# A change to a kernel

A Trainium2 kernel in Tile. Each change is traced through the code before it is run; then its result is given, and at the end why.

## The inputs

From the reference program:

~~~python
D_MODEL = 1024
BATCH = 1
SEQ = 2048
DEPTH = 1
HEAD_DIM = 64
ATT_GROUPS = ((128, 1), (512, 4), (2048, 16))
HEADS_PER_GROUP = 4
N_ATT_HEADS = HEADS_PER_GROUP * len(ATT_GROUPS)
ATT_WIDTH = N_ATT_HEADS * HEAD_DIM
ATT_MERGED = HEADS_PER_GROUP * HEAD_DIM
BLK = 128
POOL_WINDOWS = (2, 4, 8, 16)
POOL_GROUP_WIDTH = 3 * D_MODEL // 16
POOL_WIDTH = POOL_GROUP_WIDTH * len(POOL_WINDOWS)
D_FF = 4 * D_MODEL
N_IN = 3 * ATT_WIDTH + POOL_WIDTH + 2 * D_MODEL
NORM_EPS = 1e-6
ALIBI_MAX_BIAS = 8.0
kernel_name = "hybrid_dilated_attn_pool_gated_block"
_drawn_inputs = setup_inputs
def setup_inputs(seed: int = 0) -> dict:
    key = jax.random.key(seed)
    ks = jax.random.split(key, 12)
    f32 = jnp.float32
    def nrm(k, shape, fan_in):
        return jax.random.normal(k, shape, f32) * (fan_in ** -0.5)
    def gain(k, shape):
        return 1.0 + 0.02 * jax.random.normal(k, shape, f32)
    return {
        "x": jax.random.normal(ks[0], (BATCH, SEQ, D_MODEL), f32),
        "norm_mix_g": gain(ks[1], (DEPTH, D_MODEL)),
        "w_in": nrm(ks[2], (DEPTH, D_MODEL, N_IN), D_MODEL),
        "w_att_out": nrm(ks[3], (DEPTH, ATT_MERGED, D_MODEL), ATT_MERGED),
        "w_pool_grp": nrm(ks[4], (DEPTH, len(POOL_WINDOWS), POOL_GROUP_WIDTH, POOL_GROUP_WIDTH),
                          POOL_GROUP_WIDTH),
        "pool_scale": 1.0 + 0.1 * jax.random.normal(ks[5], (DEPTH, POOL_WIDTH), f32),
        "w_pool_out": nrm(ks[6], (DEPTH, POOL_WIDTH, D_MODEL), POOL_WIDTH),
        "w_out": nrm(ks[7], (DEPTH, D_MODEL, D_MODEL), D_MODEL),
        "norm_mlp_g": gain(ks[8], (DEPTH, D_MODEL)),
        "w_mlp_in": nrm(ks[9], (DEPTH, D_MODEL, D_FF), D_MODEL),
        "w_mlp_out": nrm(ks[10], (DEPTH, D_FF, D_MODEL), D_FF),
        "norm_final_g": gain(ks[11], (D_MODEL,)),
    }
def setup_inputs(seed=0):
    import zlib
    import numpy as np
    out = dict(_drawn_inputs(seed))
    spreads = {}
    factors = {'norm_mix_g': 4.755, 'norm_mlp_g': 9.392, 'norm_final_g': 8.002}
    for name, (base, spread) in spreads.items():
        noise = np.random.default_rng([zlib.crc32(name.encode()), seed]).standard_normal(out[name].shape)
        drawn = base * np.exp(spread * noise) if base else spread * noise
        out[name] = __import__('jax').numpy.asarray(drawn.astype(out[name].dtype))
    for name, factor in factors.items():
        out[name] = (out[name] * factor).astype(out[name].dtype)
    return out
~~~

## The kernel

This version passes the check below. Parts that the changes do not touch are left out, as marked.

~~~python
import math
from contextlib import ExitStack
import concourse.bass as bass
import concourse.tile as tile
from concourse import mybir
from concourse.masks import make_identity
from concourse._compat import with_exitstack
F32 = mybir.dt.float32
F32R = mybir.dt.float32r
AF = mybir.ActivationFunctionType
ALU = mybir.AluOpType
AX = mybir.AxisListType
PSUM = bass.MemoryType.PSUM
DRAM = bass.MemoryType.DRAM
P = 128
D = 1024
KD = D // P
SEQ = 2048
C = 512
NCH = SEQ // C
DFF = 4096
HD = 64
HPG = 4
NHEADS = 12
POOL_W = 768
EPS = 1e-6
MASKED = -1.0e30
SLOPES = [2.0 ** (-8.0 * (i + 1) / NHEADS) for i in range(NHEADS)]
DIL = (1, 4, 16)
POOL_SEGS = (
# ... lines 31 to 36 left out
)
H0 = 16
@with_exitstack
def trunk_kernel(ctx: ExitStack, tc, xt, w_qk, w_v, w_pz, w_grp, w_gates, w_att, w_pool, w_o, w_1, w_2, cols, out):
    nc = tc.nc
    const = ctx.enter_context(tc.tile_pool(name="const", bufs=1))
    dram = ctx.enter_context(tc.tile_pool(name="dram", bufs=1, space=DRAM))
    w_pzg_d = dram.tile([POOL_W // P, P, KD * P], F32, name="w_pzg_d")
    v_d = [dram.tile([SEQ, HPG * HD], F32, name=f"v_d{g}") for g in (1, 2)]
    o2_d = dram.tile([P, 2, SEQ], F32, name="o2_d")
    wts_d = dram.tile([NCH, 3, HPG, C], F32, name="wts_d")
    a_d = dram.tile([NCH, P, 2, C], F32, name="a_d")
    p_d = dram.tile([NCH, 6, P, C], F32, name="p_d")
    h_d = dram.tile([KD, P, SEQ], F32, name="h_d")
    ident = const.tile([P, P], F32, name="ident")
    make_identity(nc, ident)
    ones = const.tile([P, P], F32, name="ones")
    nc.vector.memset(ones, 1.0)
    colt = const.tile([P, 3 * KD + POOL_W // P], F32, name="colt")
    nc.sync.dma_start(colt, cols)
    g_mix, g_mlp, g_fin = colt[:, 0:KD], colt[:, KD:2 * KD], colt[:, 2 * KD:3 * KD]
    pscale = colt[:, 3 * KD:]
    steps = const.tile([P, 2 * P], F32, name="steps")
    nc.gpsimd.iota(steps, pattern=[[1, 2 * P]], base=-P, channel_multiplier=-1,
                   allow_small_or_imprecise_dtypes=True)
    nc.gpsimd.affine_select(steps, steps, pattern=[[-1, 2 * P]], compare_op=ALU.is_ge, fill=MASKED,
                            base=P, channel_multiplier=1)
    nc.gpsimd.affine_select(steps, steps, pattern=[[1, 2 * P]], compare_op=ALU.is_ge, fill=MASKED,
                            base=0, channel_multiplier=-1)
    inv_cnt = const.tile([P, 6, H0], F32, name="inv_cnt")
    nc.gpsimd.iota(inv_cnt, pattern=[[0, 6], [1, H0]], base=1, channel_multiplier=0,
                   allow_small_or_imprecise_dtypes=True)
    for i, segs in enumerate(POOL_SEGS):
        for p0, p1, w in segs:
            nc.vector.tensor_scalar_min(inv_cnt[p0:p1, i, :], inv_cnt[p0:p1, i, :], float(w))
    nc.vector.reciprocal(inv_cnt, inv_cnt)
    rstd = const.tile([P, SEQ], F32, name="rstd")
    rstd_col = const.tile([P, SEQ // P], F32, name="rstd_col")
    eps = const.tile([P, 1], F32, name="eps")
    nc.vector.memset(eps, EPS)
    negm2 = const.tile([P, 16 * HPG], F32, name="negm2")
    l2 = const.tile([P, 16 * HPG], F32, name="l2")
    io = ctx.enter_context(tc.tile_pool(name="io", bufs=1, reuse_waits="tile"))
    def pool_of(stack, name, **kw):
        return stack.enter_context(tc.tile_pool(name=name, bufs=1, reuse_waits="tile", **kw))
    def split_load(src, n, key, pool=None, tag="w", bufs=4, lo_on=None):
        raw = io.tile([P, n], F32, name=f"raw_{key}", tag="raw", bufs=3)
        nc.sync.dma_start(raw, src)
        hi = (pool or io).tile([P, n], F32R, name=f"hi_{key}", tag=tag + "hi", bufs=bufs)
        lo = (pool or io).tile([P, n], F32R, name=f"lo_{key}", tag=tag + "lo", bufs=bufs)
        nc.scalar.copy(hi, raw)
        (lo_on or nc.vector).tensor_sub(lo, raw, hi.bitcast(F32))
        return hi, lo
    def mm3(ps, terms):
        n = len(terms)
        for i, (lh, ll, rh, rl) in enumerate(terms):
            nc.tensor.matmul(ps, lh, rh, start=(i == 0), stop=False)
            nc.tensor.matmul(ps, lh, rl, start=False, stop=False)
            nc.tensor.matmul(ps, ll, rh, start=False, stop=(i == n - 1))
    def mm3_chunk(ps, w, u):
        (wh, wl), (uh, ul) = w, u
        mm3(ps, [(wh[:, k * P:(k + 1) * P], wl[:, k * P:(k + 1) * P], uh[k], ul[k]) for k in range(len(uh))])
    def ssq_to_rstd(pool, ps, ssq, dst, key, tags=("rs_v", "rs_y", "rs_t"), bufs=None):
        n = ssq.shape[-1]
        nc.tensor.matmul(ps, ones, ssq, start=True, stop=True)
        y = pool.tile([P, n], F32, name=f"y_{key}", tag=tags[0], bufs=bufs)
        nc.scalar.activation(y, ps, AF.Ln, scale=1.0 / D, bias=eps)
        nc.scalar.activation(y, y, AF.Exp, scale=-0.5)
        v = pool.tile([P, n], F32, name=f"var_{key}", tag=tags[1], bufs=bufs)
        nc.vector.tensor_scalar(v, ps, 1.0 / D, EPS, op0=ALU.mult, op1=ALU.add)
        t = pool.tile([P, n], F32, name=f"t_{key}", tag=tags[2], bufs=bufs)
        nc.vector.tensor_mul(t, y, y)
        nc.vector.tensor_mul(t, t, v)
        nc.vector.tensor_scalar(t, t, -0.5, 1.5, op0=ALU.mult, op1=ALU.add)
        nc.vector.tensor_mul(dst, y, t)
    def load_piece(src, key):
        t = io.tile([P, C], F32, name=f"x_{key}", tag="xk", bufs=4)
        nc.sync.dma_start(t, src)
        return t
    def load_x(c, k, key):
        return load_piece(xt[c, :, k, :], f"{key}_{k}")
    def normed(src, gain, rs, hi, lo, key, lo_on=None):
        u = io.tile([P, C], F32, name=f"u_{key}", tag="xu", bufs=2)
        nc.vector.scalar_tensor_tensor(u, src, gain, rs, op0=ALU.mult, op1=ALU.mult)
        nc.scalar.copy(hi, u)
        (lo_on or nc.vector).tensor_sub(lo, u, hi.bitcast(F32))
    xs = ExitStack()
    xpool = pool_of(xs, "xpool")
    def x_pair(key):
        return (xpool.tile([P, C], F32R, name=f"xh_{key}", tag="xh", bufs=9),
                xpool.tile([P, C], F32R, name=f"xl_{key}", tag="xl", bufs=8))
    def norm_x(c, key):
        his, los = [], []
        for k in range(KD):
            hi, lo = x_pair(f"{key}_{k}")
            normed(load_x(c, k, key), g_mix[:, k:k + 1], rstd[:, c * C:(c + 1) * C], hi, lo, f"{key}_{k}")
            his.append(hi)
            los.append(lo)
        return his, los
    def gained_x(c, key, ssq=None, pool=None):
        his, los = [], []
        for k in range(KD):
# ... lines 139 to 143 left out
            if ssq is not None:
                if k == 0:
                    nc.scalar.square(ssq, xk)
                else:
                    sq = pool.tile([P, C], F32, name=f"sq_{key}_{k}", tag="sq", bufs=2)
# ... lines 149 to 157 left out
    def ps_a1(key):
        return ps1.tile([P, C], F32, name=f"mm1_{key}", tag="mm1", bufs=8)
    folds = ExitStack()
    fold = pool_of(folds, "fold")
    for half in range(2):
        grp = fold.tile([96, 2, 2, 192], F32, name=f"grp{half}", tag="grp", bufs=2)
        nc.sync.dma_start(grp, w_grp[half])
        for quarter in range(4):
            wz = fold.tile([96, 2, 2, 256], F32, name=f"wz{half}_{quarter}", tag="wz", bufs=4)
            nc.sync.dma_start(wz, w_pz[half, quarter])
            for k in (2 * quarter, 2 * quarter + 1):
# ... lines 169 to 173 left out
                ev = fold.tile([P, 3, P], F32, name=f"pzg{half}_{k}", tag="pzg", bufs=6)
# ... lines 175 to 183 left out
    q2 = [g2pool.tile([P, 16, P], F32, name=f"q2_{hp}") for hp in range(2)]
    k2 = [g2pool.tile([P, 16, P], F32, name=f"k2_{hp}") for hp in range(2)]
    with ExitStack() as st:
        a1 = pool_of(st, "a1")
        wqk, wv = [], []
        for c in range(NCH):
            cs = slice(c * C, (c + 1) * C)
            ssq = a1.tile([P, C], F32, name=f"ssq{c}", tag="ssq", bufs=2)
# ... lines 192 to 221 left out
            for t in range(4):
                vt = a1.tile([P, 256], F32, name=f"v2n_{c}_{t}", tag="v2n", bufs=3)
# ... lines 224 to 231 left out
    def ps_mm(key):
        return psum.tile([P, C], F32, name=f"mm_{key}", tag="mm", bufs=3)
    def attn_block(g, q, ks, vs, negm, l, col, o_dst, key):
        nb = len(ks)
        W = nb * P
        st = steps[:, 2 * P - W:]
        ps_s = psum.tile([P, 2, C], F32, name=f"s_{key}", tag="s")
# ... lines 239 to 244 left out
        s = att.tile([P, HPG, 2 * P], F32, name=f"sb_{key}", tag="s", bufs=2)
# ... lines 246 to 253 left out
        ps_t = psum.tile([P, nb, C], F32, name=f"t_{key}", tag="t")
# ... lines 255 to 257 left out
        pt = att.tile([P, 2, C], F32, name=f"pt_{key}", tag="pt", bufs=2)
        nc.scalar.copy(pt[:, :nb], ps_t)
        ps_o = psum.tile([P, 2, P], F32, name=f"o_{key}", tag="o")
# ... lines 261 to 269 left out
    o2 = o2pool.tile([P, 2, SEQ], F32, name="o2")
    v2r = v_d[1].rearrange("(i r) c -> r i c", r=16)
    def attn_g2(r):
        v2 = o2pool.tile([P, 256], F32, name=f"v2_{r}", tag="v2", bufs=4)
        nc.sync.dma_start(v2, v2r[r])
        attn_block(2, [q2[hp][:, r, :] for hp in range(2)], [[k2[hp][:, r, :] for hp in range(2)]], [v2],
                   negm2, l2, r * HPG, o2.rearrange("p h (i r) -> p h r i", r=16)[:, :, r, :], f"g2_{r}")
    with ExitStack() as st:
        a2 = pool_of(st, "a2")
        zext = [a2.tile([P, H0 + C], F32, name=f"zext{n}") for n in range(6)]
        for n in range(6):
            nc.vector.memset(zext[n][:, :H0], 0.0)
        for c in range(NCH):
            u = gained_x(c, f"a2_{c}")
            for n in range(6):
# ... lines 285 to 294 left out
                pf = a2.tile([P, C], F32, name=f"pf_{c}_{n}", tag="pf", bufs=3)
# ... lines 296 to 298 left out
                while w < wmax:
                    rows = slice(min(p0 for p0, _, ww in POOL_SEGS[n] if ww > w), P)
                    s = a2.tile([P, H0 + C], F32, name=f"sum_{c}_{n}_{w}", tag="psum", bufs=2)
# ... lines 302 to 323 left out
    for c in range(NCH):
        u = xh, xl = norm_x(c, f"a3_{c}")
        ot, negm, ll = {}, {}, {}
        for g in (1, 0):
            qk = []
            for i in range(4):
# ... lines 330 to 332 left out
                t = a3p.tile([P, C], F32, name=f"qk_{c}_{g}_{i}", tag=f"q{g}" if i < 2 else f"k{g}",
# ... lines 334 to 342 left out
            for t in range(4):
# ... lines 344 to 347 left out
                vt = a3p.tile([P, 256], F32, name=f"v{g}n_{c}_{t}", tag=f"vn{g}", bufs=3 if g else 6)
# ... lines 349 to 353 left out
            if g:
                for r in range(4):
                    vt = a3p.tile([P, 256], F32, name=f"v1_{c}_{r}", tag="v1", bufs=9)
# ... lines 357 to 359 left out
            ot[g] = mg.tile([P, 2, C], F32, name=f"ot_{c}_{g}", tag=f"ot{g}", bufs=1)
            negm[g] = mg.tile([P, 4 * HPG], F32, name=f"negm_{c}_{g}", tag=f"negm{g}", bufs=2)
            ll[g] = mg.tile([P, 4 * HPG], F32, name=f"l_{c}_{g}", tag=f"l{g}", bufs=2)
# ... lines 363 to 381 left out
        nm = mg.tile([HPG, 3, C], F32, name=f"nm_{c}", tag="nm")
        lr = mg.tile([HPG, 3, C], F32, name=f"lr_{c}", tag="lr")
        for g in range(3):
            ps = psum.tile([HPG, 2, C], F32, name=f"row_{c}_{g}", tag="s")
# ... lines 386 to 399 left out
        mn = mg.tile([HPG, C], F32, name=f"mn_{c}", tag="mn")
# ... lines 401 to 410 left out
        o2c = mg.tile([P, 2, C], F32, name=f"o2c_{c}", tag="o2c")
        nc.sync.dma_start(o2c, o2_d[:, :, c * C:(c + 1) * C])
        af = mg.tile([P, 2, C], F32, name=f"af_{c}", tag="af")
        for g in range(3):
            for hp in range(2):
                wb = mg.tile([P, C], F32, name=f"wb_{c}_{g}_{hp}", tag="wb", bufs=3)
# ... lines 417 to 430 left out
    with ExitStack() as st:
        bp = pool_of(st, "b")
        psb = pool_of(st, "psb", space=PSUM)
        stats = []
        def b_stats():
            sc, sv = stats.pop()
            ssq_to_rstd(bp, ps_b(f"st{sc}"), sv, rstd[:, sc * C:(sc + 1) * C], f"h{sc}", ("sig", "mt", "sig"), 2)
        def ps_b(key):
            return psb.tile([P, C], F32, name=f"mmb_{key}", tag="mmb", bufs=8)
        def gate(c, br, e, u):
            w = split_load(w_gates[(1 - br) * KD + e], D, f"bg_{c}_{br}_{e}")
            ps = ps_b(f"bg_{c}_{br}_{e}")
            mm3_chunk(ps, w, u)
            return ps
        def pair(what, c, srcs):
            his, los = [], []
            for n, src in enumerate(srcs):
                t = load_piece(src, f"{what}_{c}_{n}")
                hi = bp.tile([P, C], F32R, name=f"{what}h_{c}_{n}", tag=what + "h", bufs=len(srcs))
                lo = bp.tile([P, C], F32R, name=f"{what}l_{c}_{n}", tag=what + "l", bufs=len(srcs))
                nc.scalar.copy(hi, t)
                nc.vector.tensor_sub(lo, t, hi.bitcast(F32))
                his.append(hi)
                los.append(lo)
            return his, los
        ahead = []
        for c in range(NCH):
# ... lines 458 to 466 left out
            for br in range(2):
                if br:
                    aa = pair("a", c, [a_d[c, :, hp] for hp in range(2)])
                for e in range(KD):
                    if e == 2 and stats:
                        b_stats()
                    ps = ahead.pop(0) if ahead else gate(c, br, e, u)
                    sig = bp.tile([P, C], F32, name=f"sig_{c}_{br}_{e}", tag="sig", bufs=2)
                    nc.scalar.activation(sig, ps, AF.Sigmoid)
                    ps2 = ps_b(f"bo_{c}_{br}_{e}")
                    if br == 0:
                        w = split_load(w_pool[e], POOL_W, f"bp_{c}_{e}")
                        mm3_chunk(ps2, w, pp)
                        m = bp.tile([P, C], F32, name=f"mf_{c}_{e}", tag="mf", bufs=KD)
                        nc.vector.tensor_mul(m, sig, ps2)
                        mf.append(m)
                    else:
# ... lines 484 to 488 left out
                        t = bp.tile([P, C], F32, name=f"mt_{c}_{e}", tag="mt", bufs=2)
                        nc.vector.tensor_mul(t, sig, ps2)
                        nc.vector.tensor_add(t, t, mf[e])
                        hi = bp.tile([P, C], F32R, name=f"mh_{c}_{e}", tag="mh", bufs=8)
                        lo = bp.tile([P, C], F32R, name=f"ml_{c}_{e}", tag="ml", bufs=8)
                        nc.scalar.copy(hi, t)
                        nc.vector.tensor_sub(lo, t, hi.bitcast(F32))
                        mh.append(hi)
                        ml.append(lo)
            if c < NCH - 1:
                ssq = bp.tile([P, C], F32, name=f"hss_{c}", tag="hss", bufs=1)
            else:
                ssq = io.tile([P, C], F32, name=f"hss_{c}", tag="xk", bufs=4)
            for e in range(KD):
                w = split_load(w_o[e], D, f"bw_{c}_{e}")
                h = bp.tile([P, C], F32, name=f"h_{c}_{e}", tag="h", bufs=3)
# ... lines 505 to 507 left out
                nc.vector.tensor_add(h, ps, h)
                nc.gpsimd.dma_start(h_d[e, :, c * C:(c + 1) * C], h)
                if e == 0:
                    nc.scalar.square(ssq, h)
                else:
                    sq = bp.tile([P, C], F32, name=f"hsq_{c}_{e}", tag="hsq", bufs=2)
                    nc.scalar.square(sq, h)
                    nc.vector.tensor_add(ssq, ssq, sq)
            stats.append((c, ssq))
    HT = SEQ // 2
    NT = HT // C
    NB = DFF // P // 2
    NF = 2
    with ExitStack() as st:
        cp = pool_of(st, "c")
        pc = pool_of(st, "psc", space=PSUM)
        def norm_half(hf):
            m = []
            for t in range(NT):
                his, los = [], []
                at = slice(hf * HT + t * C, hf * HT + (t + 1) * C)
                for k in range(KD):
                    key = f"m_{hf}_{t}_{k}"
                    if t == 0:
                        hi, lo = x_pair(key)
                    else:
                        hi = cp.tile([P, C], F32R, name=f"mh_{key}", tag="mh", bufs=KD)
                        lo = cp.tile([P, C], F32R, name=f"ml_{key}", tag="ml", bufs=KD)
                    hk = load_piece(h_d[k, :, at], f"hk_{key}")
                    normed(hk, g_mlp[:, k:k + 1], rstd[:, at], hi, lo, key, nc.gpsimd if k % 2 else None)
                    his.append(hi)
                    los.append(lo)
                m.append((his, los))
            return m
        def hidden(hf, b, m):
            fs = (2 * b, 2 * b + 1)
            w, hid = {}, {}
            order = [(f, t) for f in fs for t in range(NT)]
            if b == 0:
                order.sort(key=lambda ft: ft[1])
            for f, t in order:
                if f not in w:
                    w[f] = split_load(w_1[f], D, f"c1_{hf}_{f}")
                    hid[f] = (cp.tile([P, HT], F32R, name=f"hh_{hf}_{f}", tag="hh", bufs=4),
                              cp.tile([P, HT], F32R, name=f"hl_{hf}_{f}", tag="hl", bufs=4))
                hh, hl = hid[f]
                ts = slice(t * C, (t + 1) * C)
                ps = pc.tile([P, C], F32, name=f"z_{hf}_{f}_{t}", tag="z", bufs=4)
                mm3_chunk(ps, w[f], m[t])
                rl = cp.tile([P, C], F32, name=f"rl_{hf}_{f}_{t}", tag="rl", bufs=3)
                nc.scalar.activation(rl, ps, AF.Relu)
                nc.vector.tensor_mul(rl, rl, rl)
                nc.scalar.copy(hh[:, ts], rl)
                nc.vector.tensor_sub(hl[:, ts], rl, hh[:, ts].bitcast(F32))
            return [hid[f] for f in fs]
        def project(hf, b, hid, acc):
            t0 = hf * HT
            w2 = [split_load(w_2[f], D, f"c2_{hf}_{f}") for f in range(2 * b + 2 - len(hid), 2 * b + 2)]
            pieces = [(t * C, (t + 1) * C) for t in range(NT)]
            if len(hid) > 2:
                pieces = pieces[:-1] + [(HT - C, HT - C // 2), (HT - C // 2, HT)]
            for p0, p1 in pieces:
                ts = slice(p0, p1)
                key = f"{hf}_{b}_{p0}"
                ssq = None
                for e in range(KD):
                    es = slice(e * P, (e + 1) * P)
                    ps = pc.tile([P, C], F32, name=f"y_{key}_{e}", tag="y", bufs=4)[:, :p1 - p0]
                    mm3(ps, [(w[0][:, es], w[1][:, es], hh[:, ts], hl[:, ts]) for w, (hh, hl) in zip(w2, hid)])
                    if b == 0:
                        hk = load_piece(h_d[e, :, t0 + p0:t0 + p1], f"hr_{hf}_{p0}_{e}")
                        nc.vector.tensor_add(acc[e][:, ts], ps, hk)
                    else:
                        nc.vector.tensor_add(acc[e][:, ts], ps, acc[e][:, ts])
                    if b == NB - 1:
                        if e == 0:
                            ssq = cp.tile([P, C], F32, name=f"fss_{key}", tag="fss", bufs=2)[:, :p1 - p0]
                            nc.scalar.square(ssq, acc[e][:, ts])
                        else:
                            sq = cp.tile([P, C], F32, name=f"fsq_{key}_{e}", tag="rl", bufs=3)[:, :p1 - p0]
                            nc.scalar.square(sq, acc[e][:, ts])
                            (nc.gpsimd if hf and p1 < HT else nc.vector).tensor_add(ssq, ssq, sq)
                    if hf and e == 2 and finals:
                        final_rstd()
                if b == NB - 1:
                    finals.append((key, t0, p0, p1, ssq, acc))
                    if p1 == HT and hf:
                        final_rstd()
                    if len(scaled):
                        final_out()
        finals, scaled = [], []
        def final_rstd():
            key, t0, p0, p1, ssq, acc = finals.pop(0)
            n = p1 - p0
            rs = rstd[:, t0 + p0:t0 + p1]
            ps = pc.tile([P, C], F32, name=f"fst_{key}", tag="z", bufs=4)[:, :n]
            ssq_to_rstd(cp, ps, ssq, rs, f"f{key}", ("rl",) * 3, 3)
            if t0 and p1 < HT:
                warm = cp.tile([P, 1], F32, name=f"warm_{key}", tag="warm", bufs=1)
                nc.scalar.activation(warm, rs[:, 0:1], AF.Ln)
            scaled.append((key, t0, p0, p1, rs, acc))
        def final_out():
            key, t0, p0, p1, rs, acc = scaled.pop(0)
            n, ts = p1 - p0, slice(p0, p1)
            o, per = None, D // n if t0 else 1
            for e in range(KD):
                if e % per == 0:
                    o = (io.tile([P, D], F32, name=f"fo_{key}_{e}", tag="raw", bufs=3) if t0 else
                         cp.tile([P, C], F32, name=f"fo_{key}_{e}", tag="rl", bufs=3))
                oe = o[:, e % per * n:(e % per + 1) * n]
                if (e % 3 == 2) if p1 == HT and t0 else (e % 2 and not t0):
                    nc.scalar.mul(oe, acc[e][:, ts], g_fin[:, e:e + 1])
                    nc.gpsimd.tensor_mul(oe, oe, rs)
                else:
                    nc.vector.scalar_tensor_tensor(oe, acc[e][:, ts], g_fin[:, e:e + 1], rs,
                                                   op0=ALU.mult, op1=ALU.mult)
                if e % per == per - 1:
                    dst = out[(e + 1 - per) * P:(e + 1) * P, t0 + p0:t0 + p1].rearrange("(e p) t -> p e t", p=P)
                    nc.sync.dma_start(dst, o.rearrange("p (e t) -> p e t", e=per))
        steps_c = [(hf, b) for hf in range(2) for b in range(NB)]
        acc, m, pend = None, None, None
        for hf, b in steps_c + [(2, 0)]:
            nxt = None
            if hf < 2:
                if b == 0:
                    m = norm_half(hf)
                nxt = hidden(hf, b, m)
                if stats:
                    sc, sv = stats.pop()
                    ps = pc.tile([P, C], F32, name="st_last", tag="z", bufs=4)
                    ssq_to_rstd(cp, ps, sv, rstd[:, sc * C:(sc + 1) * C], f"h{sc}", ("rl",) * 3, 3)
            while finals:
                final_rstd()
                final_out()
            if pend is not None:
                phf, pb, hid = pend
                if (phf, pb) == (1, NB - 2):
                    pend = (hf, b, hid + nxt)
                    continue
                if pb == 0:
                    acc = [cp.tile([P, HT], F32, name=f"acc_{phf}_{e}", tag="acc", bufs=KD) for e in range(KD)]
                project(phf, pb, hid, acc)
            pend = (hf, b, nxt)
        while scaled:
            final_out()
    xs.close()
def kernel(x, norm_mix_g, w_in, w_att_out, w_pool_grp, pool_scale, w_pool_out, w_out, norm_mlp_g, w_mlp_in,
           w_mlp_out, norm_final_g):
    import numpy as np
    import concourse.bacc as bacc
    from concourse.bass_utils import run_bass_kernel_spmd
    def a(v):
        return np.asarray(v)
    def stat(w, nk=KD):
        n = w.shape[1] // P
        return np.ascontiguousarray(w.reshape(nk, P, n, P).transpose(2, 1, 0, 3).reshape(n, P, nk * P))
    x, w_in = a(x)[0], a(w_in)[0]
    xt = np.ascontiguousarray(x.reshape(NCH, C, KD, P).transpose(0, 3, 2, 1))
    qk = np.concatenate([w_in[:, o + g * 256:o + (g + 1) * 256] for g in range(3) for o in (0, 768)], axis=1)
    v = w_in[:, 1536:2304].reshape(2, 4, P, 3, 256).transpose(3, 0, 2, 1, 4).reshape(3, 2, P, D)
    pz = w_in[:, 2304:3072].T.reshape(2, 2, 2, 96, 4, 256).transpose(0, 4, 3, 1, 2, 5)
    grp = a(w_pool_grp)[0].reshape(2, 2, 2, 96, 192).transpose(0, 3, 1, 2, 4)
    watt = a(w_att_out)[0].reshape(2, P, 2, 4, P).transpose(2, 1, 3, 0, 4).reshape(2, P, D)
    cols = np.concatenate([a(g).reshape(-1, P).T for g in (norm_mix_g, norm_mlp_g, norm_final_g, pool_scale)], axis=1)
    ins = {
        "xt": xt, "w_qk": stat(qk), "w_v": v, "w_pz": pz, "w_grp": grp,
        "w_gates": stat(w_in[:, 3072:]), "w_att": watt, "w_pool": stat(a(w_pool_out)[0], 6),
        "w_o": stat(a(w_out)[0]), "w_1": stat(a(w_mlp_in)[0]), "w_2": a(w_mlp_out)[0].reshape(DFF // P, P, D),
        "cols": cols,
    }
    ins = {f"in_{n}": np.ascontiguousarray(t) for n, t in ins.items()}
    nc = bacc.Bacc("TRN2", target_bir_lowering=False, num_devices=1)
    args = [nc.dram_tensor(n, t.shape, mybir.dt.from_np(t.dtype), kind="ExternalInput").ap() for n, t in ins.items()]
    args.append(nc.dram_tensor("out_t", (D, SEQ), F32, kind="ExternalOutput").ap())
    with tile.TileContext(nc, schedule_with_timeline_sim=True) as tc:
        trunk_kernel(tc, *args)
    r = run_bass_kernel_spmd(nc, [ins], core_ids=[0])
    return np.ascontiguousarray(r.results[0]["out_t"].T)[None]
~~~

## The check

Each version is built for the chip and then run in the instruction-level simulator with its race detector on. The run must end, and the outputs must be finite and agree with the reference within bounds. A version can fail by a data race, a semaphore race, a deadlock, NaN or inf, wrong values, a read of memory that it has not written, or a refusal by the build. The simulator fills memory that was never written with NaN and refuses most reads of bytes that still belong to an earlier tile. Tile gives a tile its slot at its first write; tiles of one tag take their slots in the order in which the code first writes them, while other ready work may be reordered; a deadlock over slots is found when the kernel is built. The race detector takes semaphore waits and drains, with what follows from them, as order. Queue order serves between TensorE's matmuls and transposes, except in the row-tile case below; on another engine it does not order a compute instruction's write after an earlier compute instruction's read, whatever the distance. It also counts as data races, when nothing orders them, two engines on one PSUM bank and 32-partition quadrant, reads included; two matmuls from different row tiles of one tiling mode into one bank and quadrant; and two Pool instructions in which different Q7 cores both read or both write the same 16 partitions, the cores being counted from each operand's start partition. A wait on an engine's compute instruction covers its earlier compute instructions. Most reads of SBUF or PSUM bytes last written under another tensor's name are refused, padding included.

## Change 1, to the kernel above

~~~diff
--- before.py
+++ after.py
@@ -36,10 +36,14 @@
     ((0, 128, 16),),
 )
 H0 = 16
+NPR = DFF // P // 2
+HT = SEQ // 2
 @with_exitstack
 def trunk_kernel(ctx: ExitStack, tc, xt, w_qk, w_v, w_pz, w_grp, w_gates, w_att, w_pool, w_o, w_1, w_2, cols, out):
     nc = tc.nc
     const = ctx.enter_context(tc.tile_pool(name="const", bufs=1))
+    mixs = ExitStack()
+    mixc = mixs.enter_context(tc.tile_pool(name="mixc", bufs=1, reuse_waits="tile"))
     dram = ctx.enter_context(tc.tile_pool(name="dram", bufs=1, space=DRAM))
     w_pzg_d = dram.tile([POOL_W // P, P, KD * P], F32, name="w_pzg_d")
     v_d = [dram.tile([SEQ, HPG * HD], F32, name=f"v_d{g}") for g in (1, 2)]
@@ -48,7 +52,11 @@
     a_d = dram.tile([NCH, P, 2, C], F32, name="a_d")
     p_d = dram.tile([NCH, 6, P, C], F32, name="p_d")
     h_d = dram.tile([KD, P, SEQ], F32, name="h_d")
-    ident = const.tile([P, P], F32, name="ident")
+    hg_d = dram.tile([KD, P, SEQ], F32, name="hg_d")
+    hss_d = dram.tile([NCH, P, C], F32, name="hss_d")
+    hid_d = [[dram.tile([NPR, P, C], F32, name=f"hid_d{hf}_{i}") for i in range(5)] for hf in range(2)]
+    w2s_d = [dram.tile([NPR, P, C], F32, name=f"w2s_d{i}") for i in range(4)]
+    ident = mixc.tile([P, P], F32, name="ident")
     make_identity(nc, ident)
     ones = const.tile([P, P], F32, name="ones")
     nc.vector.memset(ones, 1.0)
@@ -56,27 +64,28 @@
     nc.sync.dma_start(colt, cols)
     g_mix, g_mlp, g_fin = colt[:, 0:KD], colt[:, KD:2 * KD], colt[:, 2 * KD:3 * KD]
     pscale = colt[:, 3 * KD:]
-    steps = const.tile([P, 2 * P], F32, name="steps")
+    steps = mixc.tile([P, 2 * P], F32, name="steps")
     nc.gpsimd.iota(steps, pattern=[[1, 2 * P]], base=-P, channel_multiplier=-1,
                    allow_small_or_imprecise_dtypes=True)
     nc.gpsimd.affine_select(steps, steps, pattern=[[-1, 2 * P]], compare_op=ALU.is_ge, fill=MASKED,
                             base=P, channel_multiplier=1)
     nc.gpsimd.affine_select(steps, steps, pattern=[[1, 2 * P]], compare_op=ALU.is_ge, fill=MASKED,
                             base=0, channel_multiplier=-1)
-    inv_cnt = const.tile([P, 6, H0], F32, name="inv_cnt")
+    inv_cnt = mixc.tile([P, 6, H0], F32, name="inv_cnt")
     nc.gpsimd.iota(inv_cnt, pattern=[[0, 6], [1, H0]], base=1, channel_multiplier=0,
                    allow_small_or_imprecise_dtypes=True)
     for i, segs in enumerate(POOL_SEGS):
         for p0, p1, w in segs:
             nc.vector.tensor_scalar_min(inv_cnt[p0:p1, i, :], inv_cnt[p0:p1, i, :], float(w))
     nc.vector.reciprocal(inv_cnt, inv_cnt)
-    rstd = const.tile([P, SEQ], F32, name="rstd")
-    rstd_col = const.tile([P, SEQ // P], F32, name="rstd_col")
+    rstd = mixc.tile([P, SEQ], F32, name="rstd")
+    rstd_col = mixc.tile([P, SEQ // P], F32, name="rstd_col")
     eps = const.tile([P, 1], F32, name="eps")
     nc.vector.memset(eps, EPS)
-    negm2 = const.tile([P, 16 * HPG], F32, name="negm2")
-    l2 = const.tile([P, 16 * HPG], F32, name="l2")
-    io = ctx.enter_context(tc.tile_pool(name="io", bufs=1, reuse_waits="tile"))
+    negm2 = mixc.tile([P, 16 * HPG], F32, name="negm2")
+    l2 = mixc.tile([P, 16 * HPG], F32, name="l2")
+    ios = ExitStack()
+    io = ios.enter_context(tc.tile_pool(name="io", bufs=1, reuse_waits="tile"))
     def pool_of(stack, name, **kw):
         return stack.enter_context(tc.tile_pool(name=name, bufs=1, reuse_waits="tile", **kw))
     def split_load(src, n, key, pool=None, tag="w", bufs=4, lo_on=None):
@@ -431,10 +440,6 @@
     with ExitStack() as st:
         bp = pool_of(st, "b")
         psb = pool_of(st, "psb", space=PSUM)
-        stats = []
-        def b_stats():
-            sc, sv = stats.pop()
-            ssq_to_rstd(bp, ps_b(f"st{sc}"), sv, rstd[:, sc * C:(sc + 1) * C], f"h{sc}", ("sig", "mt", "sig"), 2)
         def ps_b(key):
             return psb.tile([P, C], F32, name=f"mmb_{key}", tag="mmb", bufs=8)
         def gate(c, br, e, u):
@@ -468,8 +473,6 @@
                 if br:
                     aa = pair("a", c, [a_d[c, :, hp] for hp in range(2)])
                 for e in range(KD):
-                    if e == 2 and stats:
-                        b_stats()
                     ps = ahead.pop(0) if ahead else gate(c, br, e, u)
                     sig = bp.tile([P, C], F32, name=f"sig_{c}_{br}_{e}", tag="sig", bufs=2)
                     nc.scalar.activation(sig, ps, AF.Sigmoid)
@@ -495,10 +498,7 @@
                         nc.vector.tensor_sub(lo, t, hi.bitcast(F32))
                         mh.append(hi)
                         ml.append(lo)
-            if c < NCH - 1:
-                ssq = bp.tile([P, C], F32, name=f"hss_{c}", tag="hss", bufs=1)
-            else:
-                ssq = io.tile([P, C], F32, name=f"hss_{c}", tag="xk", bufs=4)
+            ssq = bp.tile([P, C], F32, name=f"hss_{c}", tag="hss", bufs=1)
             for e in range(KD):
                 w = split_load(w_o[e], D, f"bw_{c}_{e}")
                 h = bp.tile([P, C], F32, name=f"h_{c}_{e}", tag="h", bufs=3)
@@ -507,150 +507,237 @@
                 mm3_chunk(ps, w, (mh, ml))
                 nc.vector.tensor_add(h, ps, h)
                 nc.gpsimd.dma_start(h_d[e, :, c * C:(c + 1) * C], h)
+                hg = bp.tile([P, C], F32, name=f"hg_{c}_{e}", tag="hg", bufs=2)
+                nc.scalar.mul(hg, h, g_mlp[:, e:e + 1])
+                nc.gpsimd.dma_start(hg_d[e, :, c * C:(c + 1) * C], hg)
                 if e == 0:
                     nc.scalar.square(ssq, h)
                 else:
                     sq = bp.tile([P, C], F32, name=f"hsq_{c}_{e}", tag="hsq", bufs=2)
                     nc.scalar.square(sq, h)
                     nc.vector.tensor_add(ssq, ssq, sq)
-            stats.append((c, ssq))
-    HT = SEQ // 2
-    NT = HT // C
-    NB = DFF // P // 2
-    NF = 2
+            nc.gpsimd.dma_start(hss_d[c], ssq)
+    xs.close()
+    ios.close()
+    mixs.close()
+    def split(pool, src, key, tag, bufs):
+        hi = pool.tile([P, C], F32R, name=f"{tag}h_{key}", tag=tag + "h", bufs=bufs)
+        lo = pool.tile([P, C], F32R, name=f"{tag}l_{key}", tag=tag + "l", bufs=bufs)
+        nc.scalar.copy(hi, src)
+        nc.vector.tensor_sub(lo, src, hi.bitcast(F32))
+        return hi, lo
+    def mm_acc(ps, terms, start, stop):
+        n = len(terms)
+        for i, (lh, ll, rh, rl) in enumerate(terms):
+            nc.tensor.matmul(ps, lh, rh, start=start and i == 0, stop=False, skip_group_check=True)
+            nc.tensor.matmul(ps, lh, rl, start=False, stop=False, skip_group_check=True)
+            nc.tensor.matmul(ps, ll, rh, start=False, stop=stop and i == n - 1, skip_group_check=True)
+    cps = ExitStack()
+    pc = pool_of(cps, "psc", space=PSUM)
+    def ps_c(key):
+        return pc.tile([P, C], F32, name=f"z_{key}", tag="z", bufs=8)
+    KH = KD // 2
     with ExitStack() as st:
-        cp = pool_of(st, "c")
-        pc = pool_of(st, "psc", space=PSUM)
-        def norm_half(hf):
-            m = []
-            for t in range(NT):
-                his, los = [], []
-                at = slice(hf * HT + t * C, hf * HT + (t + 1) * C)
-                for k in range(KD):
-                    key = f"m_{hf}_{t}_{k}"
-                    if t == 0:
-                        hi, lo = x_pair(key)
+        cp = pool_of(st, "c1")
+        t1s, h22s, b21s = {}, {}, {}
+        def make(hf, name):
+            out = []
+            for kk in range(KH):
+                def piece(k, t):
+                    x = cp.tile([P, C], F32, name=f"hx_{hf}_{name}_{k}_{t}", tag="hx", bufs=HX)
+                    nc.sync.dma_start(x, hg_d[k, :, hf * HT + t * C:hf * HT + (t + 1) * C])
+                    return x
+                if name == "B11":
+                    src = piece(kk, 0)
+                elif name == "T1":
+                    src = t1s[kk] = cp.tile([P, C], F32, name=f"tt_{hf}_{kk}", tag="tt", bufs=KH)
+                    a, b = piece(kk, 1), piece(kk, 0)
+                    nc.gpsimd.tensor_sub(src, a, b)
+                elif name == "T2":
+                    h22s[kk] = piece(kk + KH, 1)
+                    src = t1s[kk]
+                    nc.gpsimd.tensor_sub(src, h22s[kk], src)
+                elif name == "B22":
+                    src = h22s[kk]
+                elif name == "T3":
+                    src = h22s[kk]
+                    nc.gpsimd.tensor_sub(src, src, piece(kk, 1))
+                elif name == "B21":
+                    src = b21s[kk] = piece(kk + KH, 0)
+                else:
+                    src = t1s[kk]
+                    nc.vector.tensor_sub(src, b21s[kk], src)
+                out.append(split(cp, src, f"{hf}_{kk}", "m" + name, KH))
+            return out
+        def w2_sums(j):
+            raw = []
+            for f in (2 * j, 2 * j + 1):
+                r = cp.tile([P, D], F32, name=f"r2_{f}", tag="raw", bufs=RAWB)
+                nc.sync.dma_start(r, w_2[f])
+                raw.append(r)
+            a11, a21, a12, a22 = (r[:, i * C:(i + 1) * C] for r in raw for i in range(2))
+            for i, s in enumerate(sums(a11, a12, a21, a22, f"2_{j}")):
+                nc.gpsimd.dma_start(w2s_d[i][j], s)
+        def sums(a11, a12, a21, a22, key):
+            s1, s2, s3, s4 = (cp.tile([P, C], F32, name=f"s{i}_{key}", tag="s", bufs=SB) for i in range(1, 5))
+            nc.gpsimd.tensor_add(s1, a21, a22)
+            nc.gpsimd.tensor_sub(s2, s1, a11)
+            nc.gpsimd.tensor_sub(s4, a12, s2)
+            nc.gpsimd.tensor_sub(s3, a11, a21)
+            return s1, s2, s3, s4
+        HX, RAWB, SB, WB, ZB = 4, 4, 5, 6, 13
+        ORDER1 = ("A11 B11 b", "S1 T1 c", "S2 T2 b", "S4 B22 c", "S3 T3 b", "A12 B21 a", "A22 T4 b")
+        MADE = ("B11", "T1", "T2", "B22", "T3", "B21", "T4")
+        for hf in range(2):
+            m = {}
+            for cpl in range(NPR // 2):
+                js = (2 * cpl, 2 * cpl + 1)
+                w, bank, mid = {}, {}, {}
+                for j in js:
+                    raw = []
+                    for f in (2 * j, 2 * j + 1):
+                        r = cp.tile([P, D], F32, name=f"r1_{hf}_{f}", tag="raw", bufs=RAWB)
+                        nc.sync.dma_start(r, w_1[f])
+                        raw.append(r)
+                    a11, a12, a21, a22 = (r[:, i * C:(i + 1) * C] for r in raw for i in range(2))
+                    s1, s2, s3, s4 = sums(a11, a12, a21, a22, f"1_{hf}_{j}")
+                    w[j] = {"A11": a11, "A12": a12, "A22": a22, "S1": s1, "S2": s2, "S3": s3, "S4": s4}
+                for n, step in enumerate(ORDER1):
+                    a, b, bk = step.split()
+                    if cpl == 0:
+                        for name in ((b,) if n else ("B11",)):
+                            m[name] = make(hf, name)
+                    for j in js:
+                        key = f"{hf}_{j}"
+                        wh, wl = split(cp, w[j][a], f"{key}_{a}", "w", WB)
+                        first = (j, bk) not in bank
+                        if first:
+                            bank[j, bk] = ps_c(f"{key}_{bk}")
+                        ps = bank[j, bk]
+                        mm_acc(ps, [(wh[:, k * P:(k + 1) * P], wl[:, k * P:(k + 1) * P], *m[b][k])
+                                    for k in range(KH)], first, True)
+                        def new(what):
+                            return cp.tile([P, C], F32, name=f"z{what}_{key}", tag="zz", bufs=ZB)
+                        def relu2(t):
+                            nc.vector.scalar_tensor_tensor(t, t, 0.0, t, op0=ALU.max, op1=ALU.mult)
+                        if n in (0, 1, 2):
+                            t = mid[j, a] = new(a)
+                            nc.scalar.copy(t, ps)
+                        elif n < 6:
+                            t = mid[j, {3: "S2", 4: "S1", 5: "A11"}[n]]
+                            nc.vector.tensor_add(t, ps, t)
+                            relu2(t)
+                        else:
+                            t = mid[j, "C21"] = new("c21")
+                            nc.scalar.activation(t, ps, AF.Relu)
+                            nc.scalar.square(t, t)
+                        put = lambda i, t: nc.gpsimd.dma_start(hid_d[hf][i][j], t)
+                        c11, c12, c22 = (mid.get((j, x)) for x in ("A11", "S2", "S1"))
+                        if n == 4:
+                            put(2, c22)
+                            t = new("t3")
+                            nc.gpsimd.tensor_sub(t, c22, c12)
+                            put(4, t)
+                        elif n == 5:
+                            put(0, c11)
+                            nc.gpsimd.tensor_sub(c12, c12, c11)
+                            put(3, c12)
+                        elif n == 6:
+                            put(1, t)
+                w2_sums(hf * (NPR // 2) + cpl)
+    with ExitStack() as st:
+        cp = pool_of(st, "c2")
+        ORDER2 = ("A11 B11 b", "A12 B21 a", "S2 T2 b", "S1 T1 c", "S3 T3 b", "S4 B22 c", "A22 T4 b")
+        LAST = 4
+        def weights(name, j, hf):
+            r = cp.tile([P, C], F32, name=f"r2_{hf}_{name}_{j}", tag="raw", bufs=4)
+            if name[0] == "A":
+                f, e = 2 * j + (name[2] == "2"), int(name[1]) - 1
+                nc.sync.dma_start(r, w_2[f, :, e * C:(e + 1) * C])
+            else:
+                nc.sync.dma_start(r, w2s_d[int(name[1]) - 1][j])
+            return split(cp, r, f"{hf}_{name}_{j}", "w", 3)
+        def finish(hf, t, ys, r2):
+            at = slice(hf * HT + t * C, hf * HT + (t + 1) * C)
+            key = f"{hf}_{t}"
+            ssq = cp.tile([P, C], F32, name=f"fss_{key}", tag="fss", bufs=2)
+            for e in range(KD):
+                last = hf and t == 0 and e >= KD // 2
+                on = nc.vector if last else nc.gpsimd
+                h = cp.tile([P, C], F32, name=f"hr_{key}_{e}", tag="hr", bufs=3)
+                nc.sync.dma_start(h, h_d[e, :, at])
+                on.tensor_mul(ys[e], ys[e], r2)
+                on.tensor_add(ys[e], ys[e], h)
+                if e == 0:
+                    nc.scalar.square(ssq, ys[e])
+                else:
+                    sq = cp.tile([P, C], F32, name=f"fsq_{key}_{e}", tag="fsq", bufs=2)
+                    nc.scalar.square(sq, ys[e])
+                    nc.vector.tensor_add(ssq, ssq, sq)
+            rs = cp.tile([P, C], F32, name=f"frs_{key}", tag="frs", bufs=1)
+            ssq_to_rstd(cp, ps_c(f"fst_{key}"), ssq, rs, f"f{key}", ("fsq", "fsq", "fsq"), 2)
+            for e in range(KD):
+                nc.vector.scalar_tensor_tensor(ys[e], ys[e], g_fin[:, e:e + 1], rs, op0=ALU.mult, op1=ALU.mult)
+                nc.sync.dma_start(out[e * P:(e + 1) * P, at], ys[e])
+        for hf in range(2):
+            r2s = []
+            for t in range(2):
+                s = cp.tile([P, C], F32, name=f"hss_{hf}_{t}", tag="fss", bufs=2)
+                nc.sync.dma_start(s, hss_d[2 * hf + t])
+                r2 = cp.tile([P, C], F32, name=f"r2_{hf}_{t}", tag="r2", bufs=3)
+                ssq_to_rstd(cp, ps_c(f"st_{hf}_{t}"), s, r2, f"h{hf}_{t}", ("fsq", "fsq", "fsq"), 2)
+                nc.vector.tensor_mul(r2, r2, r2)
+                r2s.append(r2)
+            bank, res, acc = {}, {}, {}
+            for n, step in enumerate(ORDER2):
+                a, b, bk = step.split()
+                first = n in (0, 1, 3)
+                if first:
+                    bank[bk] = [ps_c(f"{hf}_{n}_{e}") for e in range(4)]
+                ps = bank[bk]
+                def load(i, j, tag, bufs):
+                    x = cp.tile([P, C], F32, name=f"x_{hf}_{n}_{j}_{i}", tag=tag, bufs=bufs)
+                    nc.sync.dma_start(x, hid_d[hf][i][j])
+                    return x
+                def operands(j):
+                    w = weights(a, j, hf)
+                    if b == "B11":
+                        src = load(0, j, "xs", 4)
+                    elif b == "B21":
+                        src = res[b, j] = load(1, j, "res", 3 * NPR)
+                    elif b == "T2":
+                        res["T1", j] = load(3, j, "res", 3 * NPR)
+                        res["B22", j] = load(2, j, "res", 3 * NPR)
+                        src = cp.tile([P, C], F32, name=f"t2_{hf}_{j}", tag="t2", bufs=3)
+                        nc.vector.tensor_sub(src, res["B22", j], res["T1", j])
+                        nc.gpsimd.tensor_sub(res["B21", j], res["B21", j], src)
+                    elif b == "T3":
+                        src = load(4, j, "xs", 4)
                     else:
-                        hi = cp.tile([P, C], F32R, name=f"mh_{key}", tag="mh", bufs=KD)
-                        lo = cp.tile([P, C], F32R, name=f"ml_{key}", tag="ml", bufs=KD)
-                    hk = load_piece(h_d[k, :, at], f"hk_{key}")
-                    normed(hk, g_mlp[:, k:k + 1], rstd[:, at], hi, lo, key, nc.gpsimd if k % 2 else None)
-                    his.append(hi)
-                    los.append(lo)
-                m.append((his, los))
-            return m
-        def hidden(hf, b, m):
-            fs = (2 * b, 2 * b + 1)
-            w, hid = {}, {}
-            order = [(f, t) for f in fs for t in range(NT)]
-            if b == 0:
-                order.sort(key=lambda ft: ft[1])
-            for f, t in order:
-                if f not in w:
-                    w[f] = split_load(w_1[f], D, f"c1_{hf}_{f}")
-                    hid[f] = (cp.tile([P, HT], F32R, name=f"hh_{hf}_{f}", tag="hh", bufs=4),
-                              cp.tile([P, HT], F32R, name=f"hl_{hf}_{f}", tag="hl", bufs=4))
-                hh, hl = hid[f]
-                ts = slice(t * C, (t + 1) * C)
-                ps = pc.tile([P, C], F32, name=f"z_{hf}_{f}_{t}", tag="z", bufs=4)
-                mm3_chunk(ps, w[f], m[t])
-                rl = cp.tile([P, C], F32, name=f"rl_{hf}_{f}_{t}", tag="rl", bufs=3)
-                nc.scalar.activation(rl, ps, AF.Relu)
-                nc.vector.tensor_mul(rl, rl, rl)
-                nc.scalar.copy(hh[:, ts], rl)
-                nc.vector.tensor_sub(hl[:, ts], rl, hh[:, ts].bitcast(F32))
-            return [hid[f] for f in fs]
-        def project(hf, b, hid, acc):
-            t0 = hf * HT
-            w2 = [split_load(w_2[f], D, f"c2_{hf}_{f}") for f in range(2 * b + 2 - len(hid), 2 * b + 2)]
-            pieces = [(t * C, (t + 1) * C) for t in range(NT)]
-            if len(hid) > 2:
-                pieces = pieces[:-1] + [(HT - C, HT - C // 2), (HT - C // 2, HT)]
-            for p0, p1 in pieces:
-                ts = slice(p0, p1)
-                key = f"{hf}_{b}_{p0}"
-                ssq = None
-                for e in range(KD):
+                        src = res["B21" if b == "T4" else b, j]
+                    return w, split(cp, src, f"{hf}_{b}_{j}", "x", 3)
+                def step_mm(e, j, ops):
+                    (wh, wl), (xh, xl) = ops
                     es = slice(e * P, (e + 1) * P)
-                    ps = pc.tile([P, C], F32, name=f"y_{key}_{e}", tag="y", bufs=4)[:, :p1 - p0]
-                    mm3(ps, [(w[0][:, es], w[1][:, es], hh[:, ts], hl[:, ts]) for w, (hh, hl) in zip(w2, hid)])
-                    if b == 0:
-                        hk = load_piece(h_d[e, :, t0 + p0:t0 + p1], f"hr_{hf}_{p0}_{e}")
-                        nc.vector.tensor_add(acc[e][:, ts], ps, hk)
+                    mm_acc(ps[e], [(wh[:, es], wl[:, es], xh, xl)], first and j == 0, j == NPR - 1)
+                for j in range(NPR):
+                    ops = operands(j)
+                    for e in range(4):
+                        step_mm(e, j, ops)
+                for e in range(4):
+                    if n in (0, 2, 3):
+                        acc[n, e] = t = cp.tile([P, C], F32, name=f"y_{hf}_{n}_{e}", tag="acc", bufs=16)
+                        nc.scalar.copy(t, ps[e])
+                    elif n < 6:
+                        t = acc[{1: 0, 4: 3, 5: 2}[n], e]
+                        nc.vector.tensor_add(t, ps[e], t)
                     else:
-                        nc.vector.tensor_add(acc[e][:, ts], ps, acc[e][:, ts])
-                    if b == NB - 1:
-                        if e == 0:
-                            ssq = cp.tile([P, C], F32, name=f"fss_{key}", tag="fss", bufs=2)[:, :p1 - p0]
-                            nc.scalar.square(ssq, acc[e][:, ts])
-                        else:
-                            sq = cp.tile([P, C], F32, name=f"fsq_{key}_{e}", tag="rl", bufs=3)[:, :p1 - p0]
-                            nc.scalar.square(sq, acc[e][:, ts])
-                            (nc.gpsimd if hf and p1 < HT else nc.vector).tensor_add(ssq, ssq, sq)
-                    if hf and e == 2 and finals:
-                        final_rstd()
-                if b == NB - 1:
-                    finals.append((key, t0, p0, p1, ssq, acc))
-                    if p1 == HT and hf:
-                        final_rstd()
-                    if len(scaled):
-                        final_out()
-        finals, scaled = [], []
-        def final_rstd():
-            key, t0, p0, p1, ssq, acc = finals.pop(0)
-            n = p1 - p0
-            rs = rstd[:, t0 + p0:t0 + p1]
-            ps = pc.tile([P, C], F32, name=f"fst_{key}", tag="z", bufs=4)[:, :n]
-            ssq_to_rstd(cp, ps, ssq, rs, f"f{key}", ("rl",) * 3, 3)
-            if t0 and p1 < HT:
-                warm = cp.tile([P, 1], F32, name=f"warm_{key}", tag="warm", bufs=1)
-                nc.scalar.activation(warm, rs[:, 0:1], AF.Ln)
-            scaled.append((key, t0, p0, p1, rs, acc))
-        def final_out():
-            key, t0, p0, p1, rs, acc = scaled.pop(0)
-            n, ts = p1 - p0, slice(p0, p1)
-            o, per = None, D // n if t0 else 1
-            for e in range(KD):
-                if e % per == 0:
-                    o = (io.tile([P, D], F32, name=f"fo_{key}_{e}", tag="raw", bufs=3) if t0 else
-                         cp.tile([P, C], F32, name=f"fo_{key}_{e}", tag="rl", bufs=3))
-                oe = o[:, e % per * n:(e % per + 1) * n]
-                if (e % 3 == 2) if p1 == HT and t0 else (e % 2 and not t0):
-                    nc.scalar.mul(oe, acc[e][:, ts], g_fin[:, e:e + 1])
-                    nc.gpsimd.tensor_mul(oe, oe, rs)
-                else:
-                    nc.vector.scalar_tensor_tensor(oe, acc[e][:, ts], g_fin[:, e:e + 1], rs,
-                                                   op0=ALU.mult, op1=ALU.mult)
-                if e % per == per - 1:
-                    dst = out[(e + 1 - per) * P:(e + 1) * P, t0 + p0:t0 + p1].rearrange("(e p) t -> p e t", p=P)
-                    nc.sync.dma_start(dst, o.rearrange("p (e t) -> p e t", e=per))
-        steps_c = [(hf, b) for hf in range(2) for b in range(NB)]
-        acc, m, pend = None, None, None
-        for hf, b in steps_c + [(2, 0)]:
-            nxt = None
-            if hf < 2:
-                if b == 0:
-                    m = norm_half(hf)
-                nxt = hidden(hf, b, m)
-                if stats:
-                    sc, sv = stats.pop()
-                    ps = pc.tile([P, C], F32, name="st_last", tag="z", bufs=4)
-                    ssq_to_rstd(cp, ps, sv, rstd[:, sc * C:(sc + 1) * C], f"h{sc}", ("rl",) * 3, 3)
-            while finals:
-                final_rstd()
-                final_out()
-            if pend is not None:
-                phf, pb, hid = pend
-                if (phf, pb) == (1, NB - 2):
-                    pend = (hf, b, hid + nxt)
-                    continue
-                if pb == 0:
-                    acc = [cp.tile([P, HT], F32, name=f"acc_{phf}_{e}", tag="acc", bufs=KD) for e in range(KD)]
-                project(phf, pb, hid, acc)
-            pend = (hf, b, nxt)
-        while scaled:
-            final_out()
-    xs.close()
+                        acc[n, e] = t = cp.tile([P, C], F32, name=f"y_{hf}_{n}_{e}", tag="acc", bufs=16)
+                        nc.vector.tensor_copy(t, ps[e])
+                if n == 5:
+                    finish(hf, 1, [acc[2, e] for e in range(4)] + [acc[3, e] for e in range(4)], r2s[1])
+            finish(hf, 0, [acc[0, e] for e in range(4)] + [acc[6, e] for e in range(4)], r2s[0])
+    cps.close()
 def kernel(x, norm_mix_g, w_in, w_att_out, w_pool_grp, pool_scale, w_pool_out, w_out, norm_mlp_g, w_mlp_in,
            w_mlp_out, norm_final_g):
     import numpy as np
~~~

### Trace

1. The diff in order.
- Module level adds `NPR = 16` and `HT = 1024`.
- `ident`, `steps`, `inv_cnt`, `rstd`, `rstd_col`, `negm2` and `l2` move to pool `mixc`. `io` gets its own stack. Both close after phase b.
- DRAM gains `hg_d`, `hss_d`, `hid_d` and `w2s_d`.
- Phase b drops `b_stats`, keeps `hss` in `bp`, adds tag `hg` with bufs=2, and stores `hg_d` and `hss_d`.
- The MLP becomes two passes in pools `c1` and `c2`, sharing PSUM tag `z` with bufs=8. Their products follow a seven-multiply 2x2 block scheme.
- `c1` uses tags `hx`, `tt`, `m*h`/`m*l`, `raw`, `s`, `wh`/`wl` and `zz`, with `HX, RAWB, SB, WB, ZB = 4, 4, 5, 6, 13`.
- `c2` uses `raw`, `wh`/`wl`, `xs`, `res`, `t2`, `xh`/`xl`, `acc`, `hr`, `fss`, `fsq`, `frs` and `r2`.

2. Do the pools close in nesting order? They open as const, mixc, io, xpool. The closes are `xs.close()`, `ios.close()`, `mixs.close()`, with `const` left. That is last in, first out. `ones`, `colt` and `eps` remain in `const`, and the new phases use only those three.

3. Does `hg` still fit in phase b? Bytes per partition:
- io: raw 12288, whi/wlo 32768, xk 8192, xu 4096, together 57344.
- xpool: 17 x 2048 = 34816.
- const and mixc: 11324.
- b from printed tags: sig 4096, mt 4096, mf 16384, mh/ml 32768, h 6144, hss 2048, hsq 4096, ph/pl 24576 and ah/al 8192 (taking six and two pieces), hg 4096, together 106496.

The sum is 209980. The Trainium skill's SBUF page gives about 208 KiB usable, which is 212992. It fits on printed lines; some of phase b is left out, so this is not absolute.

4. Does `c1` fit? hx 8192, raw 16384, s 10240, wh/wl 24576, zz 26624, tt 8192, and seven names x 2 x 4 x 2048 = 114688. The sum is 208896. `const` adds 512 + 120 + 4 and padding, about 209.6 thousand bytes. That is below 212992, so no refusal for space follows.

5. Is the algebra right in `c1`? T1 = B12-B11, T2 = B22-T1, T3 = B22-B12, T4 = B21-T2. Bank b goes P1, then P1+S2T2 = U2, then U2+S3T3 = U3, then U3+A22T4 = C21. Bank c goes S1T1, then adds S4B22. At n=3, `mid S2` becomes U2 + c = C12. At n=4, `mid S1` becomes S1T1+U3 = C22. At n=5, `mid A11` becomes C11. These agree with the blocks, and the later `start=False` matmuls add where the has_written bits were set by the first.

6. PSUM slots: each couple first writes b, b, c, c, a, a, six tiles of eight slots. The next couple's first two take free slots, and the rest wait on finished banks. No cycle shows here.

7. Tag `s`, bufs=5: two js write s1, s2, s4, s3 each. j0 takes four slots and j1's s1 the fifth. j1's s2 waits for j0's s1, whose last reader is the split at n=1. That split is the third user of `wh` (6 slots), so it does not wait on anything later. j1's s4 can take the slot of j1's s1, split at n=1, the fourth user. j1's s3 can take that of j0's s2, split at n=2, the fifth user. This chain moves.

8. Tag `hx`, bufs=HX=4. Which tiles are alive at once in `make`, with `KH = KD // 2 = 4`?
- B11: `src = piece(kk, 0)`, four tiles, each free after its split.
- T1: `a, b = piece(kk, 1), piece(kk, 0)`, two at a time, free after `nc.gpsimd.tensor_sub(src, a, b)`.
- T2: `h22s[kk] = piece(kk + KH, 1)` for kk=0..3, four tiles. They are kept.
- B22: `src = h22s[kk]` only reads them.
- T3: `src = h22s[kk]`, then `nc.gpsimd.tensor_sub(src, src, piece(kk, 1))`, then `split` reads `src`.

9. Can the T3 piece obtain a slot? At T3, kk=0, the live tiles are h22s[0], h22s[1], h22s[2] and h22s[3]: four tiles in four slots. `piece(0, 1)` issues `nc.sync.dma_start(x, ...)`, a first write that needs a fifth slot.
- h22s[0] is not released until T3's subtract and split for kk=0. That subtract reads the very `x` lacking a slot.
- h22s[1] is held until its own T3 subtract, which reads `piece(1, 1)`, later in the same tag. h22s[2] and h22s[3] are likewise held.

Could B22's split free one? No, because T3 accesses the same tile afterwards. Could reordering help? No: each of the four tiles needs another `hx` tile to finish, and none can be first written until one is released. All earlier `hx` tiles are already gone. This is met at hf=0, cpl=0, n=4.

10. Do other holds ease this? T1 results live in tag `tt`, not `hx`. B21 pieces come after T3 and are not reached. `HX` is read when `piece` runs and equals 4 by then. The value of 4 has no slack for T3.

11. `raw` with 4 slots: four per couple, last read at n=5 or n=6, then `w2_sums` takes two. No cycle. `zz` has five tiles per j, ten per couple, of 13.

12. New engine operands: GpSimd touches SBUF tiles only, PSUM is read by ScalarE or VectorE, and DMAs run DRAM to SBUF or back. `put` stores and later loads of `hid_d`, and the `w2s_d` and `hss_d` pairs, are written before `c2` reads them. No earlier refusal is seen.

13. Weighing: the `hx` cycle is certain on every schedule, and it appears when slots are allotted at the build, before any simulated access. The tight but fitting space sums are the only competitor. The forecast is that the build reports a deadlock over the `hx` slots.

Verdict before the run: it deadlocks (chance of passing: 3 in 100).

### Result

The version deadlocked.

~~~text
DeadlockException: Deadlock detected!
Tile hx_0_T3_0_1_12752 (needed by I-12753, InstDMACopy from kernel.py::548) is waiting for a slot of tag 'hx' of pool 'c1' (bufs=4); all of that tag's slots are held by hx_0_T2_4_1_12636, hx_0_T2_5_1_12643, hx_0_T2_6_1_12650, hx_0_T2_7_1_12657.
Tile wh_0_2_A11_12992 (needed by I-12994, InstTensorCopy from kernel.py::526) is waiting for a slot of tag 'wh' of pool 'c1' (bufs=6); all of that tag's slots are held by wh_0_0_A12_12848, wh_0_0_A22_12912, wh_0_0_S3_12780, wh_0_1_A12_12870, wh_0_1_A22_12932, wh_0_1_S3_12802.
Tile r2_2_13268 (needed by I-13269, InstDMACopy from kernel.py::576) is waiting for a slot of tag 'raw' of pool 'c1' (bufs=4); all of that tag's slots are held by r1_0_4_12968, r1_0_5_12970, r1_0_6_12980, r1_0_7_12982.
Tile s2_1_0_3_12985 (needed by I-12989, InstTensorTensor from kernel.py::584) is waiting for a slot of tag 's' of pool 'c1' (bufs=5); all of that tag's slots are held by s1_1_0_2_12972, s1_1_0_3_12984, s2_1_0_2_12973, s3_1_0_2_12974, s4_1_0_2_12975.
If the tiles on a line above must be live at the same time, raise bufs= for their tag or give some of them another tag.
  line 769, in kernel: with tile.TileContext(nc, schedule_with_timeline_sim=True) as tc:
~~~

## Trying a fix

Steps 8 and 9 found this fault. The first line of the message is their cycle: `hx_0_T3_0_1` waits while `hx_0_T2_4_1` to `hx_0_T2_7_1`, the four `h22s`, hold all 4 slots. `HX` must be 5. The same slip sits in `c2`: `fsq`, bufs=2, must hold `y`, `var` and `t`, so 3.

~~~diff
--- before.py
+++ after.py
@@ -586,5 +586,5 @@
             nc.gpsimd.tensor_sub(s3, a11, a21)
             return s1, s2, s3, s4
-        HX, RAWB, SB, WB, ZB = 4, 4, 5, 6, 13
+        HX, RAWB, SB, WB, ZB = 5, 4, 5, 6, 12
         ORDER1 = ("A11 B11 b", "S1 T1 c", "S2 T2 b", "S4 B22 c", "S3 T3 b", "A12 B21 a", "A22 T4 b")
         MADE = ("B11", "T1", "T2", "B22", "T3", "B21", "T4")
@@ -672,9 +672,9 @@
                     nc.scalar.square(ssq, ys[e])
                 else:
-                    sq = cp.tile([P, C], F32, name=f"fsq_{key}_{e}", tag="fsq", bufs=2)
+                    sq = cp.tile([P, C], F32, name=f"fsq_{key}_{e}", tag="fsq", bufs=3)
                     nc.scalar.square(sq, ys[e])
                     nc.vector.tensor_add(ssq, ssq, sq)
             rs = cp.tile([P, C], F32, name=f"frs_{key}", tag="frs", bufs=1)
-            ssq_to_rstd(cp, ps_c(f"fst_{key}"), ssq, rs, f"f{key}", ("fsq", "fsq", "fsq"), 2)
+            ssq_to_rstd(cp, ps_c(f"fst_{key}"), ssq, rs, f"f{key}", ("fsq", "fsq", "fsq"), 3)
             for e in range(KD):
                 nc.vector.scalar_tensor_tensor(ys[e], ys[e], g_fin[:, e:e + 1], rs, op0=ALU.mult, op1=ALU.mult)
@@ -686,5 +686,5 @@
                 nc.sync.dma_start(s, hss_d[2 * hf + t])
                 r2 = cp.tile([P, C], F32, name=f"r2_{hf}_{t}", tag="r2", bufs=3)
-                ssq_to_rstd(cp, ps_c(f"st_{hf}_{t}"), s, r2, f"h{hf}_{t}", ("fsq", "fsq", "fsq"), 2)
+                ssq_to_rstd(cp, ps_c(f"st_{hf}_{t}"), s, r2, f"h{hf}_{t}", ("fsq", "fsq", "fsq"), 3)
                 nc.vector.tensor_mul(r2, r2, r2)
                 r2s.append(r2)
~~~

The fifth `hx` slot serves the first T3 piece, and the slots released by the subtracts and splits serve the others. `ZB` falls from 13 to 12, still above the ten `zz` tiles of a couple, so `c1` keeps its 208896 bytes. `c2` grows by 2048 bytes to 202752. With three `fsq` slots `t` can be written beside `y` and `var`. The waits on `wh`, `raw` and `s` follow from the stalled T3. The remaining risk is a hidden race or a value error in code that has not run yet. Chance of passing: 84 in 100.

The patched version passed the check.

The run confirms that the patched version builds and agrees with the reference; it was not run on a chip. The patch cures the slot cycle. It gives up one `zz` slot of prefetch, 13 to 12. In "`HX` must be 5", "must" is too strong: the message also offers another tag for the kept tiles. The `fsq` hunks and the cut of `ZB` were not tested alone.

## Why change 1 failed

The rule is the one stated under "The check": a tile gets its slot at its first write, and tiles of one tag are first written in code order. A tag therefore needs a slot for each tile kept, plus room for whatever must be written before the first is released.

Before the change, in the printed lines, nothing from `load_piece` was kept over a later load of its tag: `normed`, the split in `pair` or an add used it up at once. The three temporaries of `ssq_to_rstd` had `("rl",) * 3, 3` in the MLP, and in phase b `("sig", "mt", "sig")` with two slots each.

On a chip. The build stops while the instructions are being ordered, so no program exists and nothing reaches a chip.

The trace in hindsight. The forecast was right, and steps 8 and 9 decided it. Step 13 is false where it calls the space sums "the only competitor". `ssq_to_rstd` called with `("fsq", "fsq", "fsq"), 2` keeps y and v live when t is first written: three tiles for two slots, by the code a second deadlock in `c2`, not named by the message and not run alone. The patched version raises that tag to 3. It passed with the `c1` sum unchanged, so that sum does fit; step 3's rests partly on left-out lines.

To carry over. When tiles of a slot-limited tag are kept across later steps, count them together with any tile of that tag that must be written before the first can be released; likewise count the live tiles where one tag is passed for several temporaries.
